# A change to a kernel

A Trainium2 kernel in raw Bass. Each change is traced through the code before it is run; then its result is given, and at the end why.

## The inputs

From the reference program:

~~~python
D_MODEL = 2048
BATCH = 1
SEQ = 256
DEPTH = 2
HEAD_DIM = 128
N_SLOTS = D_MODEL // HEAD_DIM
N_EVEN = (DEPTH + 1) // 2
N_ODD = DEPTH // 2
NSA_HEADS = 8
NSA_GROUPS = 2
NSA_HPG = NSA_HEADS // NSA_GROUPS
CMP_BLOCK = 32
CMP_STRIDE = 16
CMP_HIDDEN = 256
SEL_BLOCK = 64
SEL_TOP_N = 16
WINDOW = 512
MLA_HEADS = 8
MLA_Q_RANK = 512
MLA_KV_RANK = 256
MLA_NOPE = 128
MLA_ROPE = 64
MLA_V = 128
DSA_HEADS = 16
DSA_KV_HEADS = 4
IDX_HEADS = 16
IDX_DIM = 64
IDX_ROPE = 32
DSA_TOPK_MAX = 256
REL_BUCKETS = 32
REL_MAX_DIST = 128
FFN_HIDDEN = 4096
CONV_WIDTH = 3
ROPE_THETA = 10000.0
EPS = 1e-6
Q_BLOCK = 128
NEG = -1e30
FORCE = 1e9
EVEN_COLS = NSA_HEADS * HEAD_DIM + 6 * NSA_GROUPS * HEAD_DIM + 3 * NSA_HEADS + MLA_Q_RANK + MLA_KV_RANK + MLA_ROPE
EVEN_OUT = NSA_HEADS * HEAD_DIM + MLA_HEADS * MLA_V
ODD_COLS = DSA_HEADS * HEAD_DIM + 2 * DSA_KV_HEADS * HEAD_DIM + IDX_HEADS * IDX_DIM + IDX_DIM + IDX_HEADS
ODD_OUT = DSA_HEADS * HEAD_DIM
~~~

The reference program's inputs, by name, type and shape:

~~~text
x: float32 [1, 256, 2048]
c: float32 [1, 2048]
rel_bias: float32 [32, 16]
ada_w: float32 [2, 2, 2048, 6144]
ada_b: float32 [2, 2, 6144]
norm_g: float32 [2, 2, 2048]
ev_w_in: float32 [1, 2048, 3416]
ev_w_out: float32 [1, 2048, 2048]
nsa_qk_g: float32 [1, 2, 128]
cmp_pe: float32 [1, 2, 32, 128]
cmp_w1: float32 [1, 2, 4096, 256]
cmp_b1: float32 [1, 2, 256]
cmp_w2: float32 [1, 2, 256, 128]
cmp_b2: float32 [1, 2, 128]
mla_q_norm_g: float32 [1, 512]
mla_kv_norm_g: float32 [1, 256]
mla_w_uq: float32 [1, 512, 1536]
mla_w_ukv: float32 [1, 256, 2048]
mla_nope_g: float32 [1, 2, 128]
mla_rope_g: float32 [1, 2, 64]
od_w_in: float32 [1, 2048, 4176]
od_w_out: float32 [1, 2048, 2048]
dsa_qk_g: float32 [1, 2, 128]
ffn_w_up: float32 [2, 2048, 8192]
ffn_conv_w: float32 [2, 3, 8192]
ffn_conv_b: float32 [2, 8192]
ffn_w_down: float32 [2, 4096, 2048]
~~~

## The kernel

This version passes the check below. Parts that the changes do not touch are left out, as marked.

~~~python
import math
from contextlib import ExitStack, contextmanager
import numpy as np
import concourse.bass as bass
from concourse import mybir
F32 = mybir.dt.float32
F32R = mybir.dt.float32r
ALU = mybir.AluOpType
ACT = mybir.ActivationFunctionType
AX_X = mybir.AxisListType.X
P = 128
D = 2048
S = 256
ST = S // P
KT = D // P
HD = 128
NSA_H, NSA_G, MLA_H, DSA_H, DSA_KV = 8, 2, 8, 16, 4
Q_RANK, KV_RANK, ROPE = 512, 256, 64
IDX_H, IDX_D, IDX_ROPE = 16, 64, 32
BANK_TURNS = (0, 2, 1, 3)
# ... lines 21 to 28 left out
E_Q, E_KV, E_GATE = 0, NSA_H * HD, NSA_H * HD + 6 * NSA_G * HD
E_CQ = E_GATE + 3 * NSA_H
E_CKV, E_KPE = E_CQ + Q_RANK, E_CQ + Q_RANK + KV_RANK
E_COLS = E_KPE + ROPE
# ... lines 33 to 36 left out
O_IW = O_IK + IDX_D
O_COLS = O_IW + IDX_H
NB = 512
UK = 1
RING = 8
UNIT = UK * NB
ROWS = {}
# ... lines 44 to 46 left out
    ROWS[_name] = (_at, _n)
# ... lines 48 to 52 left out
PRM = CB_COL + 2 * 2 * FT
# ... lines 54 to 97 left out
class Signal:
    def __init__(self, handle):
        self.handle, self.n = handle, 0
class Lane:
    def __init__(self, eng):
        self.eng, self.last = eng, None
    def done(self, ins, sig):
        ins.then_inc(sig.handle, 1)
        sig.n = sig.n + 1
        self.last = (sig, sig.n)
    def after(self):
        if self.last is not None:
            self.eng.wait_ge(self.last[0].handle, self.last[1])
# ... lines 111 to 122 left out
        self.last = (tail, tail.n)
NATIVE = "ev_mid"
AHEAD = 6
def weight_plan():
    at, native, plan, skipped = 0, 0, {}, {}
# ... lines 128 to 133 left out
def even_middle():
    mla = [("mla", b, j) for b in range(3) for j in range(Q_RANK // P)] + [("mla", b, j) for b in range(3, 7) for j in range(2)]
    late = mla[-6:]
    mla, mix = mla[:-6], []
# ... lines 138 to 142 left out
def trunk_program(nc, x, c, rel_bias, ada_w, ada_b, norm_g, ev_w_in, ev_w_out, nsa_qk_g, cmp_pe, cmp_w1, cmp_b1,
# ... lines 144 to 146 left out
    PLAN, SKIPPED = weight_plan()
# ... lines 148 to 156 left out
    with ctx:
# ... lines 158 to 161 left out
        def sig(name):
            return Signal(sem(name))
# ... lines 164 to 166 left out
        hT_lo = sb("hT_lo", [P, KT, S], F32R)
        bias = sb("bias", [P, SLOTS, S])
        acc = sb("acc", [P, 3, D])
        aring = sb("aring", [P, 2, D])
# ... lines 171 to 175 left out
        prm = sb("prm", [P, PRM])
        ropeg = sb("ropeg", [P, 2 * ROPE])
# ... lines 178 to 187 left out
        cbias = sb("cbias", [P, ST, NCMP, NSA_H])
        gs = sb("gs", [P, 3])
        root = sb("root", [P, 1])
        NORMED = ST * O_COLS
        SPLIT = NORMED + ST * D
        def layout(*tensors):
            with ExitStack() as region:
                return [region.enter_context(nc.sbuf_tensor(*t)) for t in tensors]
# ... lines 196 to 204 stand in the diff
        actF, = layout(("actF", [P, FT * S], F32))
        wide_r, side_r = layout(("wide_r", [P, NORMED], F32R), ("side_r", [P, 7168], F32R))
        act_lo, _, act_hi = layout(("act_lo", [P, FT, S], F32R), ("below_act_hi", [P, NORMED - FT * S], F32),
# ... lines 208 to 213 left out
        ps = ctx.enter_context(nc.psum_tensor("ps", [P, 8, 512], F32))
# ... lines 215 to 218 left out
        ev = wide[:, 0:ST * E_COLS].rearrange("p (t n) -> p t n", t=ST)
        od = wide[:, 0:ST * O_COLS].rearrange("p (t n) -> p t n", t=ST)
        xn = side[:, 0:ST * D].rearrange("p (t n) -> p t n", t=ST)
        KVF = MLA_H * 2 * HD
        QF = MLA_H * (HD + ROPE)
        kvf = side[:, 0:ST * KVF].rearrange("p (t n) -> p t n", t=ST)
        qf = side[:, ST * KVF:ST * (KVF + QF)].rearrange("p (t n) -> p t n", t=ST)
# ... lines 226 to 231 left out
        tail = ST * E_COLS
# ... lines 233 to 237 left out
        kcT = wide[:, tail + 1400:tail + 1400 + NSA_G * NCMP]
# ... lines 239 to 260 left out
        ada_landed = [sem(f"ada_landed{s}") for s in range(4)]
        toep_out, toep_in, out_stored = sem("toep_out"), sem("toep_in"), sem("out_stored")
        acc_bias = sem("acc_bias")
        unit_used = sig("unit_used")
        dve_s = sig("dve_s")
        ada_used = sig("ada_used")
        acc_clear = sig("acc_clear")
        sums_done, sums_row, cols_done = sig("sums_done"), sig("sums_row"), sig("cols_done")
        hi_ok, lo_ok = sig("hi_ok"), sig("lo_ok")
        h_hi, h_lo = sig("h_hi"), sig("h_lo")
        prm_T = sig("prm_T")
        prm_ok = sig("prm_ok")
        cs_ok, ones_ok = sig("cs_ok"), sig("ones_ok")
        modc_ok = sig("modc_ok")
        xsq, xsd, xn_ok = sig("xsq"), sig("xsd"), sig("xn_ok")
        xT = sig("xT")
        hT_act, hT_dve = sig("hT_act"), sig("hT_dve")
        proj_out = sig("proj_out")
        gate_red, gate_ok = sig("gate_red"), sig("gate_ok")
        res_out, res_half = sig("res_out"), sig("res_half")
        up_conv, up_silu, up_pair = sig("up_conv"), sig("up_silu"), sig("up_pair")
        cw_ok, gconv = sig("cw_ok"), sig("gconv")
        rev_mm, rev_ok, cb_mm, cb_ok = sig("rev_mm"), sig("rev_ok"), sig("cb_mm"), sig("cb_ok")
        (ev_sq, ev_var, ev_nrm, gates_raw, gates_ok, ek_T, ek_ok, flat_ok, hid_ok, kc_T, kc_sq, kc_var, kc_ok, kcT_ok,
         vc_ok, mla_out, mla_sq, mla_var, mla_nrm) = (sig(n) for n in (
             "ev_sq", "ev_var", "ev_nrm", "gates_raw", "gates_ok", "ek_T", "ek_ok", "flat_ok", "hid_ok", "kc_T", "kc_sq",
             "kc_var", "kc_ok", "kcT_ok", "vc_ok", "mla_out", "mla_sq", "mla_var", "mla_nrm"))
        (od_sq, od_var, od_nrm, dk_T, dk_ok, irope, iq_T, iq_ok, idx_mm, irel, isum) = (sig(n) for n in (
            "od_sq", "od_var", "od_nrm", "dk_T", "dk_ok", "irope", "iq_T", "iq_ok", "idx_mm", "irel", "isum"))
        sel_ok, ident_ok = sig("sel_ok"), sig("ident_ok")
        flipped, bias_ok = sig("flipped"), sig("bias_ok")
        block = ctx.enter_context(nc.Block())
# ... lines 293 to 298 stand in the diff
                n = src.shape[0]
                sp.dma_start(rows[at:at + n, r, :], src).then_inc(rows_in, 16)
                n_params[0] += 1
            row_load(0, ROWS["c"][0], c.rearrange("o (k p) -> (o k) p", p=P))
            row_load(0, ROWS["norm_g"][0], norm_g.rearrange("i j (k p) -> (i j k) p", p=P))
            row_load(0, ROWS["nsa_g"][0], nsa_qk_g.rearrange("o g p -> (o g) p"))
            row_load(0, ROWS["dsa_g"][0], dsa_qk_g.rearrange("o g p -> (o g) p"))
            row_load(0, ROWS["nope_g"][0], mla_nope_g.rearrange("o g p -> (o g) p"))
            row_load(0, ROWS["qn_g"][0], mla_q_norm_g.rearrange("o (k p) -> (o k) p", p=P))
            row_load(0, ROWS["kvn_g"][0], mla_kv_norm_g.rearrange("o (k p) -> (o k) p", p=P))
            row_load(0, ROWS["b1"][0], cmp_b1.rearrange("o g (k p) -> (o g k) p", p=P))
# ... lines 310 to 314 left out
            for dst, src in ((con[:, :], k_con), (hot, k_hot), (negrow, k_neg), (tbl, rel_bias),
                             (w2, cmp_w2.rearrange("o g (k p) n -> p (o g) k n", p=P)),
                             (b2, cmp_b2.rearrange("o g n -> o (g n)")),
                             (ropeg[:, :], bass.AP(mla_rope_g.tensor, 0, [[0, P], [1, 2 * ROPE]]))):
# ... lines 319 to 335 left out
            matrix(6 * KT, ev_w_in[0], KT, 6 * NB, E_COLS - 6 * NB)
            for m, (kind, a, u) in enumerate(MIX + MIX_LATE):
                g = PLAN["ev_mid"] + m
                if kind == "cmp":
# ... lines 340 to 343 left out
                else:
                    matrix(g, mla_w_ukv[0][u * UK * P:(u + 1) * UK * P, :], 1, (a - 3) * NB, NB)
            def narrow(name, w, units):
# ... lines 347 to 356 stand in the diff
            def up(name, w):
                with sp.Fori(0, 4) as i:
# ... lines 359 to 372 stand in the diff
                sp.wait_ge(res_out.handle, 3 * 4 + b + 1)
# ... lines 374 to 460 stand in the diff
            lane.done(nc.gpsimd.memset(ones[:, :], 1.0), ones_ok)
            def clear(n, thirds):
                for t in thirds:
# ... lines 464 to 468 left out
            def load(m, n, t, k, extra=0):
                slot, landed_, _ = mod_slot(m)
                slots = 4 if m < FIRST_MOD else 2
# ... lines 472 to 484 left out
            for n in range(4):
# ... lines 486 to 491 left out
                per = len(MOD_PASS[n])
                with pool.Fori(0, MOD_PASSES[n]) as i:
                    for j, (t, step, k) in enumerate(MOD_PASS[n]):
                        load(first_mod(n) + j, n, t, i * step + k, i * per)
                rest = [(first_mod(n) + per * MOD_PASSES[n] + j, n, t, k) for j, (t, k) in enumerate(MOD_REST[n])]
                if n % 2 == 0:
                    ahead = (GATE_UNITS[0] - per * MOD_PASSES[0] + CMP_REST if n == 0 else INDEX_REST) + 2
                    for args in rest[:ahead]:
                        load(*args)
                    att, rest = (EVA, ODA)[n // 2], rest[ahead:]
                    for m in range(len(att.units)):
                        if m % 2 == 1 and rest:
                            load(*rest.pop(0))
                        pool.wait_ge(att.w_ok.handle, m + 1)
# ... lines 506 to 512 stand in the diff
                    load(*args)
        def pe_attention(pe, lane, att, product):
            units, qh = att.units, att.qh
            def queries(n):
                if n >= len(units) or n not in att.first_of:
                    return
                q = qh[n]
# ... lines 520 to 528 stand in the diff
                    ins = nc.tensor.transpose(ps[:, Q_B, t * P:(t + 1) * P], col, ident)
                lane.done(ins, att.q_raw)
            def rotary(n):
                if n >= len(units) or units[n][0] != "mla":
                    return
                h = units[n][1]
                pe.wait_ge(att.q_ok.handle, qh[n] + 1)
                for t in range(ST):
                    ins = nc.tensor.transpose(ps[0:ROPE, Q_B, t * P:(t + 1) * P],
                                              qf[:, t, h * (HD + ROPE) + HD:(h + 1) * (HD + ROPE)], ident)
                lane.done(ins, att.r_raw)
            def logits(n):
                q, b = qh[n], S_B
                kind, h = units[n]
                pe.wait_ge(att.q_ok.handle, q + 1)
                if kind == "mla":
                    pe.wait_ge(att.r_ok.handle, h + 1)
                if n >= 1:
                    pe.wait_ge(att.l_ok.handle, n)
                qs = qT[:, q % 2, :]
                if kind == "cmp":
                    g = h // (NSA_H // NSA_G)
                    for t in range(ST):
                        ins = nc.tensor.matmul(ps[:, b, t * P:t * P + NCMP], qs[:, t * P:(t + 1) * P],
                                               kcT[:, g * NCMP:(g + 1) * NCMP], start=True, stop=True)
                else:
# ... lines 555 to 562 stand in the diff
                            if kind == "dsa":
                                parts.append((ident_r[:, :], selm[:, off:off + nk]))
                        for j, (l, r) in enumerate(parts):
                            ins = nc.tensor.matmul(ps[:, b, off:off + nk], l, r, start=j == 0, stop=j == len(parts) - 1)
                lane.done(ins, att.s_ok)
            def output(n):
                kind, h = units[n]
                b = T_B
# ... lines 571 to 577 stand in the diff
                else:
                    nc.tensor.transpose(ps[:, b, 0:P], p[:, S:S + P], ident)
                    nc.tensor.transpose(ps[:, b, P:2 * P], p[:, 0:P], ident)
                    ins = nc.tensor.transpose(ps[:, b, 2 * P:3 * P], p[:, P:2 * P], ident)
                lane.done(ins, att.t_ok)
            def values(n):
                kind, h = units[n]
                q = qh[n]
                first, last = n in att.first_of, n in att.last_of
                if first and q >= 1:
                    pe.wait_ge(att.o_out.handle, q)
                pe.wait_ge(att.pt_ok.handle, n + 1)
                o = ps[:, O_B, 0:S]
                g = h // 4
                if kind == "cmp":
                    ins = nc.tensor.matmul(o, vc[:, g * HD:(g + 1) * HD], PT[0:NCMP, n % 2, 0:S], start=first, stop=last)
                else:
                    v = {"slc": lambda t: ev[:, t, kv_col(3, g):kv_col(3, g) + HD],
                         "win": lambda t: ev[:, t, kv_col(5, g):kv_col(5, g) + HD],
                         "mla": lambda t: kvf[:, t, h * 2 * HD + HD:(h + 1) * 2 * HD],
                         "dsa": lambda t: od[:, t, O_V + g * HD:O_V + (g + 1) * HD]}[kind]
                    late = ps[:, O_B, P:S]
                    if first:
                        nc.tensor.matmul(late, v(1), PT[:, n % 2, 2 * P:3 * P], start=True, stop=False)
                        nc.tensor.matmul(late, v(0), PT[:, n % 2, P:S], start=False, stop=True)
                        ins = nc.tensor.matmul(ps[:, O_B, 0:P], v(0), PT[:, n % 2, 0:P], start=True, stop=True)
                    else:
                        nc.tensor.matmul(late, v(1), PT[:, n % 2, 2 * P:3 * P], start=False, stop=False)
                        ins = nc.tensor.matmul(o, v(0), PT[:, n % 2, 0:S], start=False, stop=last)
                lane.done(ins, att.o_ok)
            queries(0)
            queries(1)
            for n in range(len(units) + PRODUCT_AT):
# ... lines 611 to 615 left out
                for q, b in products_at(att, n):
                    pe.wait_ge(att.o_out.handle, q + 1)
# ... lines 618 to 622 left out
        def _(pe):
# ... lines 624 to 634 left out
            for t in range(ST):
                for j in range(NCMP):
                    d0 = FWD0 + t * P - CMP_STRIDE * j - (CMP_BLOCK - 1)
                    ins = nc.tensor.matmul(ps[:, 3, (t * NCMP + j) * NSA_H:(t * NCMP + j + 1) * NSA_H],
                                           hotf[:, d0:d0 + P], tbl[:, 0:NSA_H], start=True, stop=True)
# ... lines 640 to 647 left out
            def column_sums(n):
                pe.wait_ge(ones_ok.handle, 1)
                for t in range(2):
                    pe.wait_ge(ada_used.handle, first_mod(n) - 1 + t)
                    for j in range(4):
                        ins = nc.tensor.matmul(ps[32 * j:32 * j + 32, sums_bank(n) + t, :], ones[:, 0:32],
                                               acc[:, t, j * NB:(j + 1) * NB], start=True, stop=True)
                lane.done(ins, sums_done)
            def column_turn(n):
                pe.wait_ge(sums_row.handle, n + 1)
                for t in range(2):
                    for j in range(4):
                        ins = nc.tensor.transpose(ps[:, sums_bank(n) + t, j * P:(j + 1) * P], mrow[:, t, j * P:(j + 1) * P], ident)
# ... lines 661 to 669 left out
                        for t in range(ST):
                            ins = nc.tensor.transpose(ps[:, 4 + b % 4, k * S + t * P:k * S + (t + 1) * P],
                                                      xn[:, t, (2 * b + k) * P:(2 * b + k + 1) * P], ident)
                    lane.done(ins, xT)
# ... lines 674 to 680 stand in the diff
                    g = PLAN[name] + first + u
                    if pairs_before is not None:
                        pe.wait_ge(h_lo.handle, pairs_before + u // 2 + 1)
                    w_hi, w_lo = (r[:, g % RING, 0:UK * n].rearrange("p (k n) -> p k n", k=UK)
                                  for r in (ring_hi, ring_lo))
                    for k in range(UK):
                        start, stop = u == 0 and k == 0, u == units - 1 and k == UK - 1
                        pe.wait_ge(hi_ok.handle, extra * UK + nth(name, first + u, k))
                        for t in range(ST):
                            o = ps[:, bank + t, 0:n]
                            hi, lo = (x(u * UK + k, t) for x in left)
# ... lines 692 to 694 left out
                        for t in range(ST):
                            ins = nc.tensor.matmul(ps[:, bank + t, 0:n], left[0](u * UK + k, t), w_lo[:, k, :], start=False, stop=stop)
# ... lines 697 to 708 left out
            def gate_rows(n, js=range(4)):
                pe.wait_ge(ada_used.handle, first_mod(n) + GATE_UNITS[n])
                for j in js:
# ... lines 712 to 720 stand in the diff
                        hi, lo = (x(kt, t) for x in left)
                        nc.tensor.matmul(ps[:, 2 * b + t, :], hi, w_hi, start=start, stop=False)
                        nc.tensor.matmul(ps[:, 2 * b + t, :], lo, w_hi, start=False, stop=False)
                    pe.wait_ge(lo_ok.handle, nth(name, at, 0))
                    for t in range(ST):
                        ins = nc.tensor.matmul(ps[:, 2 * b + t, :], left[0](kt, t), w_lo, start=False, stop=stop)
                    lane.done(ins, unit_used)
# ... lines 728 to 734 stand in the diff
                gate_rows(n, range(2, 4))
                rows_block(name, 2 * KT, KT, NB, 4, left, part=(6, KT))
                pe.wait_ge(gate_ok.handle, 4 * n + 4)
                column_sums(n + 1)
                pe.wait_ge(res_out.handle, 4 * n + 1)
                rows_block(name, 3 * KT, KT, NB, 0, left, part=(0, 6))
                column_turn(n + 1)
                rows_block(name, 3 * KT, KT, NB, 0, left, part=(6, KT))
# ... lines 743 to 757 left out
            def up(name, f):
                def one_pass(i):
                    for s in range(2):
                        if f > 0 or not isinstance(i, int):
                            pe.wait_ge(up_pair.handle, i * 8 + (32 * f + 4 * s - 4))
                        for gv in range(2):
                            for u in range(KT):
                                at = 2 * KT * s + KT * gv + u
                                g = PLAN[name] + at
                                if isinstance(i, int) and at < KT:
                                    pe.wait_ge(h_lo.handle, PAIRS_BEFORE[2 * f + 1, "in"] + u // 2 + 1)
                                w_hi, w_lo = (r[:, g % RING, :].rearrange("p (k n) -> p k n", k=UK) for r in (ring_hi, ring_lo))
                                for k in range(UK):
                                    kt = u * UK + k
                                    o = [ps[:, 4 * s + 2 * gv + q // 2, (q % 2) * S:(q % 2 + 1) * S] for q in range(4)]
                                    pe.wait_ge(hi_ok.handle, i * (4 * KT) + nth(name, at, k))
# ... lines 774 to 778 left out
                                    pe.wait_ge(lo_ok.handle, i * (4 * KT) + nth(name, at, k))
# ... lines 780 to 786 left out
            def even_mixer():
# ... lines 788 to 814 left out
                def mix(units):
                    for kind, a, u in units:
# ... lines 817 to 826 left out
                        else:
                            w = ring[:, g % RING, :].rearrange("p (k n) -> p k n", k=UK)
                            first, tiles = (8, Q_RANK // P) if a < 3 else (12, KV_RANK // P)
                            for k in range(UK):
                                kt = u * UK + k
# ... lines 832 to 908 left out
        def _(act):
            lane = Lane(act)
            def run(sig_, out_, in_, f, chain=False, **kw):
                if chain:
                    lane.after()
                ins = nc.scalar.activation(out_, in_, f, **kw)
                if sig_ is not None:
                    lane.done(ins, sig_)
            def x_squares(b, scratch=sgate, half=None):
                for t in range(ST):
# ... lines 919 to 922 left out
                    run(xsq, scratch[:, 0:2, :].rearrange("p b s -> p (b s)"), x_sb[:, t, b * NB:(b + 1) * NB], ACT.Square, chain=True,
                        scale=D ** -0.5, accum_out=xst[:, b, t:t + 1])
# ... lines 925 to 954 left out
            def normed(n):
# ... lines 956 to 962 left out
                for b in range(8):
                    if b % 2 == 0:
                        act.wait_ge(xT.handle, 8 * n + b + 1)
                        for k in range(2):
                            kt = 2 * b + k
# ... lines 968 to 1027 left out
            def down(name, n, next_name):
                units = FT
                for u in range(units // 2):
                    act.wait_ge(up_pair.handle, 32 * (n // 2) + turns_for(u))
                    run(h_hi, act_hi[:, 2 * u:2 * u + 2, :], act_pair(u), ACT.Copy)
# ... lines 1033 to 1053 left out
            def squares(sig_, col, src, width):
                run(sig_, scr[:, 0:width], src, ACT.Square, chain=True, scale=width ** -0.5, accum_out=st[:, col:col + 1])
            def attention(att, name):
                units, qh = att.units, att.qh
                def queries(n):
                    if n >= len(units) or n not in att.first_of:
                        return
                    q = qh[n]
                    kind, h = units[n]
                    act.wait_ge(att.q_raw.handle, q + 1)
# ... lines 1064 to 1083 stand in the diff
                    act.wait_ge(att.t_ok.handle, n + 1)
                    if n >= 2:
                        act.wait_ge(att.o_ok.handle, n - 1)
                    if kind == "cmp":
                        run(att.pt_ok, PT[0:NCMP, n % 2, 0:S], ps[0:NCMP, T_B, 0:S], ACT.Copy)
                    else:
                        run(att.pt_ok, PT[:, n % 2, :], ps[:, T_B, 0:3 * P], ACT.Copy)
                def rounded(n):
                    q = head_at(att, n, LAG + 2)
                    if q is not None:
                        act.wait_ge(att.o_ok.handle, n - LAG - 1)
# ... lines 1095 to 1104 stand in the diff
                        highs(name, 2 * q, 2 * q + 2)
                    if n < len(units):
                        exps(n)
            def even_mixer():
                lane.after()
                for t in range(ST):
                    for j, (c0, wd) in enumerate(((E_CQ, Q_RANK), (E_CKV, KV_RANK), (E_KPE, ROPE))):
                        squares(ev_sq, 48 + 3 * t + j, ev[:, t, c0:c0 + wd], wd)
                act.wait_ge(ev_var.handle, 1)
                run(ev_sq, st[:, 0:54], st[:, 0:54], ACT.Sqrt)
                run(gates_raw, ev[:, :, E_GATE:E_GATE + 3 * NSA_H], ev[:, :, E_GATE:E_GATE + 3 * NSA_H], ACT.Sigmoid)
                act.wait_ge(ek_T.handle, 2)
                for b in range(2):
                    run(ek_ok, kT[:, 2 * b:2 * b + 2, :], ps[:, 4 + b, :].rearrange("p (k s) -> p k s", k=2), ACT.Copy,
                        scale=prm[:, ROWS["nsa_g"][0] + 1:ROWS["nsa_g"][0] + 2])
                for b in range(3):
                    act.wait_ge(ek_T.handle, 3 + b)
                    for k in range(2):
                        col = ROWS["qn_g"][0] + 2 * b + k
                        run(ek_ok, hT[:, 8 + 2 * b + k, :], ps[:, 4 + b, k * S:(k + 1) * S], ACT.Copy, scale=prm[:, col:col + 1])
                act.wait_ge(ek_T.handle, 6)
                run(ek_ok, kpT[:, :], ps[0:ROPE, 7, 0:S], ACT.Copy)
                def hidden(a):
                    act.wait_ge(unit_used.handle, mix_end("cmp", a, 15))
                    for hc in range(2):
                        col = ROWS["b1"][0] + 2 * a + hc
                        run(hid_ok, hid[:, a, hc, :], ps[:, 4 + 2 * a + hc, 0:NSA_G * NCMP], ACT.Gelu_apprx_tanh, bias=prm[:, col:col + 1])
                def mla_block(b):
                    act.wait_ge(unit_used.handle, mix_end("mla", b, 3 if b < 3 else 1))
                    for t in range(ST):
                        d = qf[:, t, b * NB:(b + 1) * NB] if b < 3 else kvf[:, t, (b - 3) * NB:(b - 2) * NB]
                        run(mla_out if t == 1 else None, d, ps[:, 2 * (b % 2) + t, :], ACT.Copy)
# ... lines 1137 to 1168 left out
            def odd_mixer():
# ... lines 1170 to 1173 left out
                for b in range(2):
                    run(dk_ok, kT[:, 2 * b:2 * b + 2, :], ps[:, 4 + b, :].rearrange("p (k s) -> p k s", k=2), ACT.Copy,
                        scale=prm[:, ROWS["dsa_g"][0] + 1:ROWS["dsa_g"][0] + 2])
# ... lines 1177 to 1200 left out
            def up(name, f):
                def one_pass(i):
                    for s in range(2):
                        first = isinstance(i, int) and s == 0
                        for u in range(2 * KT):
                            if not (first and u < AHEAD):
                                high(name, 2 * KT * s + u, i * (4 * KT))
                            if not first and u % 8 == 5:
                                if u == 5:
                                    act.wait_ge(cw_ok.handle, i * 4 + (16 * f + 2 * s))
                                    act.wait_ge(unit_used.handle, i * (4 * KT) + (PLAN[name] + 2 * KT * s))
# ... lines 1212 to 1217 left out
                act.wait_ge(unit_used.handle, PLAN[name] + 16 * KT)
# ... lines 1219 to 1233 left out
        def _(dve):
            lane = Lane(dve)
            v = nc.vector
            def put(ins, sig_=None):
                lane.done(ins, sig_ if sig_ is not None else dve_s)
# ... lines 1239 to 1247 left out
            def mod_unit(m, t, col, extra=0):
                slot, landed_, before = mod_slot(m)
                dve.wait_ge(landed_, extra * (4 if m < FIRST_MOD else 8) + 16 * (before + 1))
                lane.after()
                put(v.scalar_tensor_tensor(acc[:, t, :], slot, col, acc[:, t, :], ALU.mult, ALU.add), ada_used)
            def sums_cleared(n):
                dve.wait_ge(acc_clear.handle, CLEARED[n + 1])
                dve.wait_ge(acc_bias, 16 * CLEARED[n + 1])
# ... lines 1256 to 1276 left out
            def loop_unit(n, j, i):
                t, _, k = MOD_PASS[n][j]
                at = k if t == 2 else 4 + k
# ... lines 1280 to 1314 left out
            def columns(n):
                dve.wait_ge(cols_done.handle, n + 1)
                shift, scale = (ps[:, sums_bank(n) + t, :].rearrange("p (b g r) -> p g b r", b=4, g=4)[:, :, :, 0] for t in range(2))
# ... lines 1318 to 1321 left out
            def modulate(n):
# ... lines 1323 to 1328 left out
                for b in range(1, 8, 2):
                    dve.wait_ge(xT.handle, 8 * n + b + 1)
                    for k in range(2):
                        kt = 2 * b + k
# ... lines 1333 to 1342 left out
            def residual(name, n, units, b):
# ... lines 1344 to 1346 left out
                dve.wait_ge(unit_used.handle, PLAN[name] + units * (2 if heads and b == 0 else b + 1))
# ... lines 1348 to 1354 left out
            def heads_out(name, n, next_name):
                late = len(MOD_REST[n]) - rest_at[n]
# ... lines 1357 to 1373 left out
            def down(name, n, next_name):
# ... lines 1375 to 1382 left out
                late = len(MOD_REST[n]) - rest_at[n]
# ... lines 1384 to 1401 left out
            def in_proj(name, n, pairs, cols):
                per = len(MOD_PASS[n])
# ... lines 1404 to 1416 left out
                for u in range(KT):
                    low(name, 2 * KT * pairs + u, w=UK * (cols - 2 * pairs * NB))
                    if u % 4 == 3 and rest_at[n] < GATE_UNITS[n] - per * pairs:
# ... lines 1420 to 1431 left out
                put(v.tensor_tensor(x3, x3, r.unsqueeze(2).broadcast_to([P, heads, x3.shape[2]]), ALU.mult), sig_)
            def attention(att, name, n_sub, every):
                units, qh = att.units, att.qh
# ... lines 1435 to 1445 stand in the diff
                        else:
                            i0, o = src[:, off:off + nk], l[:, off:off + nk]
                            b0 = 0 if t == 1 else P
                            b = causal[:, b0:S] if kind == "mla" else bias[:, h, b0:S]
                        put(v.tensor_tensor_reduce(o, i0, b, -1.0, -TAKEN, ALU.add, ALU.min, nmx[:, n % 3, t:t + 1]),
                            att.l_ok if t == 0 else None)
                def weights(n):
                    kind, h = units[n]
                    dve.wait_ge(att.p_ok.handle, n + 1)
                    lane.after()
                    gated = kind in ("cmp", "slc", "win")
                    put(v.reciprocal(rw[:, n % 3, :], sm[:, n % 3, :]), None if gated else att.w_ok)
                    if gated:
                        lane.after()
                        col = E_GATE + 3 * h + ("cmp", "slc", "win").index(kind)
                        put(v.tensor_tensor(rw[:, n % 3, :], rw[:, n % 3, :], ev[:, :, col], ALU.mult), att.w_ok)
                def remainder(n):
# ... lines 1463 to 1469 stand in the diff
                    if 0 <= n - 1 < len(units):
                        weights(n - 1)
                    if n < len(units):
                        logits(n)
                    remainder(n)
                    q = head_at(att, n, SPLIT_AT + 1)
# ... lines 1476 to 1479 left out
            def even_mixer():
                dve.wait_ge(ek_T.handle, 1)
                for a in range(2):
                    for g in range(NSA_G):
                        for hh in range(2):
                            src = ps[:, 6 + a, g * S + 16 * hh:g * S + 16 * hh + 240].rearrange("p (j l) -> p j l", l=16)
                            dst = flat[:, a, 16 * hh:16 * hh + 16, g * NCMP:(g + 1) * NCMP].rearrange("p l j -> p j l")
                            pe_ = prm[:, PE_COL + a * 32 + 16 * hh:PE_COL + a * 32 + 16 * hh + 16]
# ... lines 1488 to 1493 left out
                for t in range(ST):
                    r = st[:, 24 * t:24 * t + 24]
                    hd = lambda c0, k: ev[:, t, c0:c0 + k * HD].rearrange("p (h d) -> p h d", h=k)
                    scale_heads(hd(kv_col(2, 0), 2), r[:, 12:14], 2, ev_nrm)
                    scale_heads(hd(kv_col(4, 0), 2), r[:, 16:18], 2, ev_nrm)
                    for j, (c0, wd) in enumerate(((E_CQ, Q_RANK), (E_CKV, KV_RANK))):
                        put(v.tensor_scalar(ev[:, t, c0:c0 + wd], ev[:, t, c0:c0 + wd], st[:, 48 + 3 * t + j:49 + 3 * t + j],
                                            None, ALU.mult), ev_nrm)
                    put(v.scalar_tensor_tensor(ev[:, t, E_KPE:E_KPE + ROPE], ev[:, t, E_KPE:E_KPE + ROPE], st[:, 50 + 3 * t:51 + 3 * t],
                                               ropeg[:, ROPE:2 * ROPE], ALU.mult, ALU.mult), ev_nrm)
                H2 = ROPE // 2
# ... lines 1505 to 1620 left out
            def up(name, f):
# ... lines 1622 to 1628 left out
                def one_pass(i):
                    loop_cs(n, i)
                    j = 0
                    for s in range(2):
# ... lines 1633 to 1635 left out
                        for u in range(2 * KT):
                            if not (first and u < AHEAD):
                                low(name, 2 * KT * s + u, i * (4 * KT))
                            if not first and u % 8 == 5:
                                at = 4 * s - 4 + BANK_TURNS[u // 8]
# ... lines 1641 to 1679 left out
~~~

## The check

Each version is built for the chip and then run in the instruction-level simulator with its race detector on. The run must end, and the outputs must be finite and agree with the reference within bounds. A version can fail by a data race, a semaphore race, a deadlock, NaN or inf, wrong values, a read of memory that it has not written, or a refusal by the build. The simulator fills memory that was never written with NaN and refuses most reads of bytes that still belong to an earlier tile.

## Change 1, to the kernel above

~~~diff
--- before.py
+++ after.py
@@ -196,9 +196,9 @@
         wide, side, kT, kpT, qT, knT, qpT, L, PT = layout(
             ("wide", [P, NORMED], F32),
             ("side", [P, 7168], F32),
-            ("kT", [P, 4, S], F32), ("kpT", [ROPE, S], F32), ("qT", [P, 2, S], F32), ("knT", [P, 2, S], F32),
-            ("qpT", [ROPE, 2, S], F32),
-            ("L", [P, 3, 3 * P], F32),
+            ("kT", [P, 4, S], F32), ("kpT", [ROPE, S], F32), ("qT", [P, 2, S], F32), ("knT", [P, S], F32),
+            ("qpT", [ROPE, S], F32),
+            ("L", [P, 4, 3 * P], F32),
             ("PT", [P, 2, 3 * P], F32))
         _, first_ring = layout(("below_first_ring", [P, NORMED + 7168], F32), ("first_ring", [P, 2, D], F32))
         _, hT_hi = layout(("below_hT_hi", [P, SPLIT], F32), ("hT_hi", [P, KT, S], F32R))
@@ -293,6 +293,87 @@
         def wsrc(w, k0, kn, c0, n):
             return w[k0 * P:(k0 + kn) * P, c0:c0 + n] if isinstance(c0, int) else w[k0 * P:(k0 + kn) * P, bass.ds(c0, n)]
         n_params = [0]
+        STAGE_IN = ("ev_in", "up0", "od_in", "up1")
+        FIRST_MOD = 2 * KT
+        MOD_PASSES = (3, 4, 4, 4)
+        ONE, TWO = [(0, 1, 0), (1, 1, 0)], [(0, 2, 0), (1, 2, 0), (0, 2, 1), (1, 2, 1)]
+        GATE4 = [(2, 4, k) for k in range(4)]
+        MOD_PASS = (GATE4 + ONE, GATE4 + TWO, GATE4 + ONE, GATE4)
+        MOD_REST = ([(2, k) for k in range(12, KT)] + [(t, k) for k in range(3, KT) for t in (0, 1)],
+                    [(t, k) for k in range(8, KT) for t in (0, 1)],
+                    [(t, k) for k in range(4, KT) for t in (0, 1)], [])
+        GATE_UNITS = (3 * 6 + 4, 4 * 8, 4 * 6, KT)
+        def first_mod(n):
+            return FIRST_MOD + 3 * KT * n
+        def sums_bank(n):
+            return 2 if n == 0 else 6
+        def mod_slot(m):
+            if m < FIRST_MOD:
+                return (aring[:, m % 4, :] if m % 4 < 2 else first_ring[:, m % 4 - 2, :]), ada_landed[m % 4], m // 4
+            return aring[:, m % 2, :], ada_landed[m % 2], FIRST_MOD // 4 + (m - FIRST_MOD) // 2
+        CLEARED = (2, 5, 8, 11, 12)
+        CMP_REST, INDEX_REST = 3, 8
+        EV_UNITS = []
+        for h in range(NSA_H):
+            EV_UNITS += [("cmp", h), ("slc", h), ("win", h), ("mla", h)]
+        OD_UNITS = [("dsa", h) for h in range(DSA_H)]
+        def qheads(units):
+            n, res, last = -1, [], None
+            for kind, h in units:
+                key = (kind == "mla", h)
+                if key != last:
+                    n, last = n + 1, key
+                res.append(n)
+            return res
+        class Att:
+            def __init__(self, tag, units):
+                self.units, self.qh = units, qheads(units)
+                self.q_raw, self.q_ok = sig(f"{tag}_q_raw"), sig(f"{tag}_q_ok")
+                self.r_raw, self.r_ok = sig(f"{tag}_r_raw"), sig(f"{tag}_r_ok")
+                self.s_ok = sig(f"{tag}_s_ok")
+                self.l_ok = sig(f"{tag}_l_ok")
+                self.p_ok = sig(f"{tag}_p_ok")
+                self.w_ok = sig(f"{tag}_w_ok")
+                self.scaled = sig(f"{tag}_scaled")
+                self.t_ok, self.pt_ok = sig(f"{tag}_t_ok"), sig(f"{tag}_pt_ok")
+                self.o_ok, self.o_hi, self.o_out = sig(f"{tag}_o_ok"), sig(f"{tag}_o_hi"), sig(f"{tag}_o_out")
+                self.last_of = [n for n in range(len(units)) if n + 1 == len(units) or self.qh[n + 1] != self.qh[n]]
+                self.first_of = [0] + [n + 1 for n in self.last_of[:-1]]
+                self.kt = [h + (NSA_H if kind == "mla" else 0) for kind, h in (units[n] for n in self.first_of)]
+        EVA, ODA = Att("ev", EV_UNITS), Att("od", OD_UNITS)
+        LAG = 3
+        S_B, T_B, O_B, Q_B = 4, 5, 6, 7
+        def q_cols(att, n):
+            kind, h = att.units[n]
+            if kind == "dsa":
+                return [od[:, t, h * HD:(h + 1) * HD] for t in range(ST)]
+            if kind == "mla":
+                return [qf[:, t, h * (HD + ROPE):h * (HD + ROPE) + HD] for t in range(ST)]
+            return [ev[:, t, E_Q + h * HD:E_Q + (h + 1) * HD] for t in range(ST)]
+        def head_hi(att, q, t):
+            kind, h = att.units[att.first_of[q]]
+            if kind == "dsa":
+                return wide_r[:, t * O_COLS + h * HD:t * O_COLS + (h + 1) * HD]
+            if kind == "mla":
+                at = ST * KVF + t * QF + h * (HD + ROPE)
+                return side_r[:, at:at + HD]
+            return wide_r[:, t * E_COLS + E_Q + h * HD:t * E_COLS + E_Q + (h + 1) * HD]
+        def head_both(att, q):
+            kind, h = att.units[att.first_of[q]]
+            if kind == "dsa":
+                return wide_r[:, 0:ST * O_COLS].rearrange("p (t n) -> p t n", t=ST)[:, :, h * HD:(h + 1) * HD]
+            if kind == "mla":
+                at = h * (HD + ROPE)
+                return side_r[:, ST * KVF:ST * (KVF + QF)].rearrange("p (t n) -> p t n", t=ST)[:, :, at:at + HD]
+            return wide_r[:, 0:ST * E_COLS].rearrange("p (t n) -> p t n", t=ST)[:, :, E_Q + h * HD:E_Q + (h + 1) * HD]
+        SPLIT_AT, PRODUCT_AT = 4, 6
+        def products_at(att, n):
+            spread = lambda q: 0 if att.units[att.first_of[q]][0] in ("mla", "dsa") else 1
+            return [(q, b) for q in range(KT) for b in range(2) if att.last_of[q] + PRODUCT_AT + b * spread(q) == n]
+        def head_at(att, n, late):
+            return att.qh[n - late] if n - late in att.last_of else None
+        def kv_col(which, g):
+            return E_KV + (which * NSA_G + g) * HD
         @block.sync
         def _(sp):
             def row_load(r, at, src):
@@ -347,10 +428,10 @@
                 with sp.Fori(0, 2) as i:
                     for b in range(2):
                         matrix(PLAN[name] + units * b, w, units, i * (2 * NB) + b * NB, NB, i * (2 * units))
-            def paired(name, w):
-                for kt in range(KT):
+            def paired(name, w, att):
+                for q, kt in enumerate(att.kt):
                     for b in range(2):
-                        g = PLAN[name] + 2 * kt + b
+                        g = PLAN[name] + 2 * q + b
                         unit(g, g, w[kt * P:(kt + 1) * P, b * NB:(b + 1) * NB], ring[:, g % RING, :])
                 for b in range(2, 4):
                     matrix(PLAN[name] + KT * b, w, KT, b * NB, NB)
@@ -359,14 +440,14 @@
                     for s in range(2):
                         for gv in range(2):
                             matrix(PLAN[name] + 2 * KT * s + KT * gv, w, KT, i * (2 * NB) + (s * NB + gv * FFN), NB, i * (4 * KT))
-            paired("ev_out", ev_w_out[0])
+            paired("ev_out", ev_w_out[0], EVA)
             up("up0", ffn_w_up[0])
             narrow("down0", ffn_w_down[0], FT)
             with sp.Fori(0, 4) as i:
                 for b in range(2):
                     matrix(PLAN["od_in"] + KT * b, od_w_in[0], KT, i * (2 * NB) + b * NB, NB, i * (2 * KT))
             matrix(PLAN["od_in"] + 8 * KT, od_w_in[0], KT, 8 * NB, O_COLS - 8 * NB)
-            paired("od_out", od_w_out[0])
+            paired("od_out", od_w_out[0], ODA)
             up("up1", ffn_w_up[1])
             narrow("down1", ffn_w_down[1], FT)
             for b in range(4):
@@ -374,87 +455,6 @@
                 sp.dma_start(out.rearrange("o (t p) n -> p (o t) n", p=P)[:, :, b * NB:(b + 1) * NB],
                              x_sb[:, :, b * NB:(b + 1) * NB]).then_inc(out_stored, 16)
             sp.wait_ge(out_stored, 64)
-        STAGE_IN = ("ev_in", "up0", "od_in", "up1")
-        FIRST_MOD = 2 * KT
-        MOD_PASSES = (3, 4, 4, 4)
-        ONE, TWO = [(0, 1, 0), (1, 1, 0)], [(0, 2, 0), (1, 2, 0), (0, 2, 1), (1, 2, 1)]
-        GATE4 = [(2, 4, k) for k in range(4)]
-        MOD_PASS = (GATE4 + ONE, GATE4 + TWO, GATE4 + ONE, GATE4)
-        MOD_REST = ([(2, k) for k in range(12, KT)] + [(t, k) for k in range(3, KT) for t in (0, 1)],
-                    [(t, k) for k in range(8, KT) for t in (0, 1)],
-                    [(t, k) for k in range(4, KT) for t in (0, 1)], [])
-        GATE_UNITS = (3 * 6 + 4, 4 * 8, 4 * 6, KT)
-        def first_mod(n):
-            return FIRST_MOD + 3 * KT * n
-        def sums_bank(n):
-            return 2 if n == 0 else 6
-        def mod_slot(m):
-            if m < FIRST_MOD:
-                return (aring[:, m % 4, :] if m % 4 < 2 else first_ring[:, m % 4 - 2, :]), ada_landed[m % 4], m // 4
-            return aring[:, m % 2, :], ada_landed[m % 2], FIRST_MOD // 4 + (m - FIRST_MOD) // 2
-        CLEARED = (2, 5, 8, 11, 12)
-        CMP_REST, INDEX_REST = 3, 8
-        EV_UNITS = []
-        for h in range(NSA_H):
-            EV_UNITS += [("cmp", h), ("slc", h), ("win", h)]
-        EV_UNITS += [("mla", h) for h in range(MLA_H)]
-        OD_UNITS = [("dsa", h) for h in range(DSA_H)]
-        def qheads(units):
-            n, res, last = -1, [], None
-            for kind, h in units:
-                key = (kind == "mla", h)
-                if key != last:
-                    n, last = n + 1, key
-                res.append(n)
-            return res
-        class Att:
-            def __init__(self, tag, units):
-                self.units, self.qh = units, qheads(units)
-                self.q_raw, self.q_ok = sig(f"{tag}_q_raw"), sig(f"{tag}_q_ok")
-                self.r_raw, self.r_ok = sig(f"{tag}_r_raw"), sig(f"{tag}_r_ok")
-                self.s_ok = sig(f"{tag}_s_ok")
-                self.l_ok = sig(f"{tag}_l_ok")
-                self.p_ok = sig(f"{tag}_p_ok")
-                self.w_ok = sig(f"{tag}_w_ok")
-                self.scaled = sig(f"{tag}_scaled")
-                self.t_ok, self.pt_ok = sig(f"{tag}_t_ok"), sig(f"{tag}_pt_ok")
-                self.o_ok, self.o_hi, self.o_out = sig(f"{tag}_o_ok"), sig(f"{tag}_o_hi"), sig(f"{tag}_o_out")
-                self.last_of = [n for n in range(len(units)) if n + 1 == len(units) or self.qh[n + 1] != self.qh[n]]
-                self.first_of = [0] + [n + 1 for n in self.last_of[:-1]]
-        EVA, ODA = Att("ev", EV_UNITS), Att("od", OD_UNITS)
-        LAG = 2
-        S_B, T_B, O_B, Q_B = 4, 5, 6, 7
-        def q_cols(att, n):
-            kind, h = att.units[n]
-            if kind == "dsa":
-                return [od[:, t, h * HD:(h + 1) * HD] for t in range(ST)]
-            if kind == "mla":
-                return [qf[:, t, h * (HD + ROPE):h * (HD + ROPE) + HD] for t in range(ST)]
-            return [ev[:, t, E_Q + h * HD:E_Q + (h + 1) * HD] for t in range(ST)]
-        def head_hi(att, q, t):
-            kind, h = att.units[att.first_of[q]]
-            if kind == "dsa":
-                return wide_r[:, t * O_COLS + h * HD:t * O_COLS + (h + 1) * HD]
-            if kind == "mla":
-                at = ST * KVF + t * QF + h * (HD + ROPE)
-                return side_r[:, at:at + HD]
-            return wide_r[:, t * E_COLS + E_Q + h * HD:t * E_COLS + E_Q + (h + 1) * HD]
-        def head_both(att, q):
-            kind, h = att.units[att.first_of[q]]
-            if kind == "dsa":
-                return wide_r[:, 0:ST * O_COLS].rearrange("p (t n) -> p t n", t=ST)[:, :, h * HD:(h + 1) * HD]
-            if kind == "mla":
-                at = h * (HD + ROPE)
-                return side_r[:, ST * KVF:ST * (KVF + QF)].rearrange("p (t n) -> p t n", t=ST)[:, :, at:at + HD]
-            return wide_r[:, 0:ST * E_COLS].rearrange("p (t n) -> p t n", t=ST)[:, :, E_Q + h * HD:E_Q + (h + 1) * HD]
-        SPLIT_AT, PRODUCT_AT = 3, 5
-        def products_at(att, n):
-            spread = lambda q: 0 if att.units[att.first_of[q]][0] in ("mla", "dsa") else 1
-            return [(q, b) for q in range(KT) for b in range(2) if att.last_of[q] + PRODUCT_AT + b * spread(q) == n]
-        def head_at(att, n, late):
-            return att.qh[n - late] if n - late in att.last_of else None
-        def kv_col(which, g):
-            return E_KV + (which * NSA_G + g) * HD
         @block.gpsimd
         def _(pool):
             lane = Lane(pool)
@@ -506,7 +506,7 @@
                         for t, off, nk in ((1, 0, S), (0, S, P)):
                             if att.units[m][0] == "cmp":
                                 off, nk = t * NCMP, NCMP
-                            l = L[:, m % 3, off:off + nk]
+                            l = L[:, m % 4, off:off + nk]
                             ins = nc.gpsimd.tensor_scalar(l, l, rw[:, m % 3, t:t + 1], None, ALU.mult)
                         lane.done(ins, att.scaled)
                 for args in rest:
@@ -520,9 +520,10 @@
                 kind, h = units[n]
                 if q >= 1:
                     pe.wait_ge(att.q_ok.handle, q)
+                rotated = sum(1 for u in units[:n] if u[0] == "mla")
+                if rotated:
+                    pe.wait_ge(att.r_ok.handle, rotated)
                 if kind == "mla":
-                    if h >= 1:
-                        pe.wait_ge(att.r_ok.handle, h)
                     for t in range(ST):
                         nc.tensor.transpose(ps[:, Q_B, S + t * P:S + (t + 1) * P], kvf[:, t, h * 2 * HD:h * 2 * HD + HD], ident)
                 for t, col in enumerate(q_cols(att, n)):
@@ -555,8 +556,8 @@
                     for t, off, nk in ((1, 0, S), (0, S, P)):
                         parts = []
                         if kind == "mla":
-                            parts = [(qs[:, t * P:(t + 1) * P], knT[:, q % 2, 0:nk]),
-                                     (qpT[:, q % 2, t * P:(t + 1) * P], kpT[:, 0:nk])]
+                            parts = [(qs[:, t * P:(t + 1) * P], knT[:, 0:nk]),
+                                     (qpT[:, t * P:(t + 1) * P], kpT[:, 0:nk])]
                         else:
                             k = {"slc": h // 4, "win": 2 + h // 4, "dsa": h // 4}[kind]
                             parts = [(qs[:, t * P:(t + 1) * P], kT[:, k, 0:nk])]
@@ -571,7 +572,7 @@
                 pe.wait_ge(att.scaled.handle, n + 1)
                 if n >= 1:
                     pe.wait_ge(att.pt_ok.handle, n)
-                p = L[:, n % 3, :]
+                p = L[:, n % 4, :]
                 if kind == "cmp":
                     for t in range(ST):
                         ins = nc.tensor.transpose(ps[0:NCMP, b, t * P:(t + 1) * P], p[:, t * NCMP:(t + 1) * NCMP], ident)
@@ -674,7 +675,7 @@
             def parts_of(hi, lo):
                 return tuple((lambda k, t, x=x: x[:, k, t * P:(t + 1) * P]) for x in (hi, lo))
             def parts_of_heads(att):
-                return (lambda k, t: head_hi(att, k, t)), (lambda k, t: hT_lo[:, k, t * P:(t + 1) * P])
+                return (lambda k, t: head_hi(att, att.kt.index(k), t)), (lambda k, t: hT_lo[:, k, t * P:(t + 1) * P])
             h_parts, act_parts = parts_of(hT_hi, hT_lo), parts_of(act_hi, act_lo)
             def rows_block(name, first, units, n, bank, left, extra=0, pairs_before=None, part=None):
                 for u in range(*(part or (0, units))):
@@ -712,9 +713,9 @@
                     ins = nc.tensor.matmul(ps[:, (6 + j % 2) if n % 2 == 0 else 4 + j, :], ones[:, :], acc[:, 2, j * NB:(j + 1) * NB],
                                            start=True, stop=True)
                 lane.done(ins, gate_red)
-            def head_product(name, left):
-                def product(kt, b):
-                    at, start, stop = 2 * kt + b, kt == 0, kt == KT - 1
+            def head_product(name, att, left):
+                def product(q, b):
+                    kt, at, start, stop = att.kt[q], 2 * q + b, q == 0, q == KT - 1
                     w_hi, w_lo = (x[:, (PLAN[name] + at) % RING, :] for x in (ring_hi, ring_lo))
                     pe.wait_ge(hi_ok.handle, nth(name, at, 0))
                     for t in range(ST):
@@ -728,7 +729,7 @@
                 return product
             def heads_out(name, n, att):
                 left = parts_of_heads(att)
-                pe_attention(pe, lane, att, head_product(name, left))
+                pe_attention(pe, lane, att, head_product(name, att, left))
                 gate_rows(n, range(0, 2))
                 rows_block(name, 2 * KT, KT, NB, 4, left, part=(0, 6))
                 pe.wait_ge(gate_ok.handle, 4 * n + 2)
@@ -1064,20 +1065,20 @@
                     if q >= 2:
                         act.wait_ge(att.s_ok.handle, att.last_of[q - 2] + 1)
                     if kind == "mla":
-                        run(None, knT[:, q % 2, :], ps[:, Q_B, S:2 * S], ACT.Copy, scale=prm[:, ROWS["nope_g"][0] + 1:ROWS["nope_g"][0] + 2])
+                        run(None, knT[:, :], ps[:, Q_B, S:2 * S], ACT.Copy, scale=prm[:, ROWS["nope_g"][0] + 1:ROWS["nope_g"][0] + 2])
                     g = {"dsa": 1, "mla": 2}.get(kind, 0)
                     run(att.q_ok, qT[:, q % 2, :], ps[:, Q_B, 0:S], ACT.Copy, scale=gs[:, g:g + 1])
                 def rotary(n):
                     if n < len(units) and units[n][0] == "mla":
                         act.wait_ge(att.r_raw.handle, units[n][1] + 1)
-                        run(att.r_ok, qpT[:, qh[n] % 2, :], ps[0:ROPE, Q_B, 0:S], ACT.Copy, scale=(HD + ROPE) ** -0.5)
+                        run(att.r_ok, qpT[:, :], ps[0:ROPE, Q_B, 0:S], ACT.Copy, scale=(HD + ROPE) ** -0.5)
                 def exps(n):
                     kind, h = units[n]
                     act.wait_ge(att.l_ok.handle, n + 1)
                     for t, off, nk in ((1, 0, S), (0, S, P)):
                         if kind == "cmp":
                             off, nk = t * NCMP, NCMP
-                        run(att.p_ok if t == 0 else None, L[:, n % 3, off:off + nk], L[:, n % 3, off:off + nk], ACT.Exp, scale=-1.0,
+                        run(att.p_ok if t == 0 else None, L[:, n % 4, off:off + nk], L[:, n % 4, off:off + nk], ACT.Exp, scale=-1.0,
                             bias=nmx[:, n % 3, t:t + 1], accum_out=sm[:, n % 3, t:t + 1])
                 def probs(n):
                     kind, h = units[n]
@@ -1095,10 +1096,10 @@
                         run(att.o_hi, head_both(att, q), ps[:, O_B, 0:S].rearrange("p (t s) -> p t s", t=ST), ACT.Copy)
                 queries(0)
                 for n in range(len(units) + LAG + 2):
+                    rounded(n)
                     queries(n + 1)
                     if 0 <= n - LAG < len(units):
                         probs(n - LAG)
-                    rounded(n)
                     rotary(n + 1)
                     q = head_at(att, n, SPLIT_AT)
                     if q is not None:
@@ -1435,11 +1436,11 @@
                 def logits(n):
                     kind, h = units[n]
                     dve.wait_ge(att.s_ok.handle, n + 1)
-                    if n >= 3:
-                        dve.wait_ge(att.t_ok.handle, n - 2)
+                    if n >= 4:
+                        dve.wait_ge(att.t_ok.handle, n - 3)
                     lane.after()
                     src = ps[:, S_B, :]
-                    l = L[:, n % 3, :]
+                    l = L[:, n % 4, :]
                     for t, off, nk in ((1, 0, S), (0, S, P)):
                         if kind == "cmp":
                             i0, o, b = src[:, t * P:t * P + NCMP], l[:, t * NCMP:(t + 1) * NCMP], cbias[:, t, :, h]
@@ -1463,7 +1464,7 @@
                     q = head_at(att, n, LAG + 2)
                     if q is not None:
                         dve.wait_ge(att.o_hi.handle, q + 1)
-                        put(v.tensor_tensor(hT_lo[:, q, :].rearrange("p (t s) -> p t s", t=ST),
+                        put(v.tensor_tensor(hT_lo[:, att.kt[q], :].rearrange("p (t s) -> p t s", t=ST),
                                             ps[:, O_B, 0:S].rearrange("p (t s) -> p t s", t=ST),
                                             head_both(att, q).bitcast(F32), ALU.subtract), att.o_out)
                 for n in range(len(units) + LAG + 3):
~~~

### Trace

1. The diff in order.
- Layout: `knT` goes from [P,2,S] to [P,S], `qpT` from [ROPE,2,S] to [ROPE,S], and `L` from 3 to 4 slots.
- The shared definitions move above `@block.sync`. `EV_UNITS` now runs cmp, slc, win, mla per head. `Att.kt` is new. `LAG` goes 2→3, `SPLIT_AT` 3→4, `PRODUCT_AT` 5→6.
- SP: `paired` loads weight row `att.kt[q]` into ring unit `2q+b`.
- Pool: `L[:, m % 4]`.
- PE: `queries` waits `r_ok` for every earlier mla unit. The logits use single `knT` and `qpT`. `parts_of_heads` maps through `kt.index`, and `head_product` takes `att`.
- ACT: single `knT` and `qpT`, `L` mod 4, and `rounded(n)` moves to the front of the iteration.
- DVE: logits wait `t_ok >= n-3` from n=4, and the remainder is written to `hT_lo[:, att.kt[q]]`.

2. Space and overlays. `knT` loses 1024 B, `qpT` loses 1024 B and `L` gains 1536 B, so the total falls by 512 B. `first_ring` covers words 7168 to 11264 past NORMED. `PT` now starts at 7168+1024+256+512+256+256+1536 = 11008, where it started at 11136 before. `first_ring` overlapped `PT` before as well, so the overlay keeps its character. The overlays in left-out lines 208-213 cannot be checked.

3. Moved names. `mod_slot` needs `aring`, `first_ring` and `ada_landed`; `Att` needs `sig`; `q_cols` needs `od`, `qf` and `ev`. All are defined above the new place. SP needs EVA and ODA when its body runs, and it now finds them.

4. Head numbering. Keys alternate (False,0), (True,0), (False,1) and so on, giving 16 heads: q=2h for NSA and 2h+1 for MLA. `last_of` = 2,3,6,7,...,30,31 and `first_of` = 0,3,4,7,...,31. `kt` = 0,8,1,9,...,7,15. For ODA, `kt` = 0..15.

5. Do weights and operands agree? SP puts row block `kt` at `PLAN + 2q + b`, and the product reads `(PLAN + at) % RING` with at=2q+b. Its left operands are `head_hi(att, kt.index(kt), t)`, which is head q, and `hT_lo[:, kt]`, which DVE wrote under `att.kt[q]`. The later `rows_block` calls pass natural k: k=8 gives index 1, which is mla 0, and `hT_lo[:,8]`. The names match.

6. Product order. Even q (last 4h+2) has b=0 at 4h+8 and b=1 at 4h+9. Odd q (last 4h+3) has both at 4h+9. At n=9 the sequence is (0,1),(1,0),(1,1), so `at` runs 1,2,3 after 0 at n=8. The order is monotone. The final trip n=37 holds (14,1),(15,0),(15,1), and range(38) reaches it. For ODA q=15 falls at 21, within range(22). `start=q==0` comes first and `stop` comes last.

7. Loop ends. ACT runs n to 36: `rounded` for q=15 is at 31+5=36 and `highs` at 35. DVE runs to 37 and its remainder is at 36. Every head is covered.

8. Is single `knT` overwritten while read? ACT waits `s_ok >= last_of[q-2]+1`. For mla 1, q=3, so q-2=1, `last_of`=3 and the wait is 4, meaning mla 0's logits completed. For q=15, q-2=13, `last_of`=27, wait 28: mla 6. `qpT` is written later on ACT than that same wait. The alternation makes q-2 exactly the earlier mla head.

9. Bank 7. PE `queries(4)` (cmp 1) counts one earlier mla unit and waits `r_ok >= 1` as well as `q_ok >= 2`, so ACT has copied both contents before PE rewrites the bank. `rotary(3)` waits `q_ok >= 2`. `queries(7)` waits `r_ok >= 1` and `q_ok >= 3`. PE writes and ACT reads are kept apart.

10. `L` slots. Unit n reuses the slot of n-4. DVE waits `t_ok >= n-3`, which is completion of unit n-4's transposes. For n=4 that is `t_ok>=1`, and for n=31 it is 28. Pool and ACT finished with that slot before those transposes.

11. The statistics still have three slots, so LAG 3 looks dangerous. `rw[n%3]` is rewritten by `weights(n)` while Pool may be scaling unit n-3, and the DVE logits wait now proves only unit n-4. However, `weights(n)` waits `p_ok >= n+1`. ACT's `exps(n)` comes after `probs(n-3)` in its strict FIFO, and `probs(n-3)` waits `t_ok >= n-2`, unit n-3's transposes, which waited `scaled >= n-2`. At n=3 this is `p_ok>=4`, behind `t_ok>=1`, behind `scaled>=1`. The chain closes through ACT.
`nmx[n%3]`: `weights(n-1)` waits `p_ok>=n` before `logits(n)`, so `exps(n-3)` has ended. `sm[n%3]`: `exps(n)` waits `l_ok`, which follows `weights(n-1)` and `lane.after()`.

12. PT, T_B and O_B. `probs(n)` waits `o_ok >= n-1`, freeing `PT[n%2]`. `output(n)` waits `pt_ok >= n`. `rounded(n)` handles unit n-5 and waits `o_ok >= n-4`, the right count. A new head's values wait `o_out >= q`. The mla head is both first and last: it clears bits, finishes `late`, then starts columns 0:P, with nothing accumulated afterwards. The next cmp starts the full range, and slc and win add to set bits.

13. Does `rounded` in front of `queries` create a cycle? Rounding unit n-5 needs `values(n-5)`. PE lines 611-615 are left out. If the stages follow LAG, that is PE trip n-1, before anything waiting on ACT's `queries(n+1)`. `values(m)` then needs DVE trip m+4, whose `logits(m+4)` needs PE logits of the same trip; every stage moved by one together. PE's wait on `r_ok` at mla→cmp has the same distance as the former mla→mla wait. No cycle appears in the printed lines.

14. Ring reuse. `highs` for q runs at last+4 and needs the products of q-4. In EV those run by last-8+7 = last-1; in ODA at last+2. PE reaches both earlier. The low split on DVE at last+5 precedes the product at last+6.

15. Are mla inputs ready at unit 3, when they used to be needed at unit 24? `MIX_LATE` covers kv blocks b=4..6 (heads 2..7). ACT's attention loop, printed whole, holds no `mla_block`; that work is in `even_mixer`. PE `queries` has no `mla_nrm` wait of its own, so the order rests on left-out even_mixer lines. PE `logits(1)` does wait `l_ok>=1`, which comes from DVE's attention loop. No printed line shows a late writer, but the exact wait for unit 3 is unseen.

16. `rounded` overwrites the q columns of a finished head. Their reader was that head's own transposes, completed by then, and the rope columns are disjoint.

17. Weighing. No printed line gives a fault. The riskiest new access is `rw[n%3]` at LAG 3, closed by `probs(n-LAG)` waiting `t_ok` ahead of `exps(n)`. Single `knT` is closed by the `last_of[q-2]+1` wait. What remains open is the unseen order of mla normalisation before unit 3, and the unseen PE stage offsets. The forecast is a pass.

Verdict before the run: it passes the check (chance of passing: 79 in 100).

### Result

The version passed the check. It also gave the right result on a Trainium2 chip.

## Why change 1 passed

A near version failed with a data race:

~~~text
PsumBankConflict: PSUM bank conflict (core 0): Activation READ(ps) and the earlier PE WRITE(ps) both use PSUM bank 7, partitions 0-31, and nothing orders them: the earlier instruction is PE instruction #993 and engine Activation is only synchronized with PE instructions through #991.
Prior Instruction I-5055 :  PE Matmult out=[dt.float32@ps_set+3712:[[4096, 128], [1, 128]]] in=[dt.float32@con_set:[[736, 128], [1, 128]], dt.float32@wide_set+3544:[[8352, 128], [1, 128]]] start_tensor_calc=True stop_tensor_calc=True is_transpose=True tile_size=(128, 128) tile_position=(0, 0)  update:S[ev_q_raw]++1
[cut]
~~~

From that version to this one:

~~~diff
--- before.py
+++ after.py
@@ -521,7 +521,8 @@
                 if q >= 1:
                     pe.wait_ge(att.q_ok.handle, q)
+                rotated = sum(1 for u in units[:n] if u[0] == "mla")
+                if rotated:
+                    pe.wait_ge(att.r_ok.handle, rotated)
                 if kind == "mla":
-                    if h >= 1:
-                        pe.wait_ge(att.r_ok.handle, h)
                     for t in range(ST):
                         nc.tensor.transpose(ps[:, Q_B, S + t * P:S + (t + 1) * P], kvf[:, t, h * 2 * HD:h * 2 * HD + HD], ident)
~~~

PE `queries` writes `ps[:, Q_B, ...]`, bank 7. ACT `rotary` reads the same bank through `ps[0:ROPE, Q_B, 0:S]` after it has already counted `q_ok`, so the next head's wait on `q_ok` does not cover that read.

The near version waits on `r_ok` only under `if kind == "mla": if h >= 1`. With the interleaved `EV_UNITS`, a cmp unit follows each mla unit except the last, and such a cmp unit skips the wait.

The message shows it. The PE write updates `ev_q_raw` at element 3712 = 7·512 + 128, the t=1 half. Its source is `wide` at 3544 = 3416 + 128, query head 1, hence `queries(4)`. The ACT reader is not named; it is likely `rotary(3)`, the copy into `qpT`, which fits partitions 0-31.

This version computes `rotated` over `units[:n]` and waits `att.r_ok.handle, rotated`; for n=4 that is 1, so the copy ends before the transposes start.

In the first kernel all mla heads stood last, so every query after a rotary was itself mla, and `h` counted the earlier ones. The code and the message decide the race. The Trainium skill's PSUM page states that two engines on one bank and quadrant at once collide, with wrong reads.

The trace in hindsight. The forecast was right. Step 9 decided it: `queries(4)` waits `r_ok >= 1` and `q_ok >= 2`, the very wait that the near version lacks for cmp.

Step 13's "values(m) then needs DVE trip m+4" holds where m is the first unit of a head after the first: `values(m)` waits `o_out >= q`, and DVE writes the remainder of the head that ended at m-1 in trip m+4, after `logits(m+4)`. For the other units the printed wait is `pt_ok >= m+1`.

Step 13 also guessed the PE stage offsets from left-out lines, step 14 leaned on them, and step 15 left open the wait ahead of mla unit 3. The pass shows no deadlock or race there in the simulated run; the left-out lines still do not show which wait does it.

To carry over. When units of different kinds are interleaved, recheck each wait guarded by a kind: whichever unit next writes a PSUM bank and quadrant that a second engine also reads for one kind must be ordered after that read, and where nothing that the writing engine already waits for covers it (as `q_ok` does not here), it needs something that does, such as a wait with a count taken over all earlier units of that kind.
